# Rescheduling the streamed AdaLN weight rows around the first layer-norm boundary and the mLSTM output-gate projection

A Trainium2 kernel in Tile, reviewed for correctness before it was run.

## The reference

~~~python
import jax, jax.numpy as jnp
from jax import lax
import numpy as np
D_MODEL = 2048
BATCH = 1
SEQ = 256
DEPTH = 1
N_FOX_HEADS = 8
FOX_HEAD_DIM = D_MODEL // 16
FOX_WIDTH = N_FOX_HEADS * FOX_HEAD_DIM
N_MLSTM_HEADS = 4
MLSTM_V_DIM = D_MODEL // 8
MLSTM_QK_DIM = MLSTM_V_DIM // 2
MLSTM_WIDTH = N_MLSTM_HEADS * MLSTM_V_DIM
MLSTM_QK_WIDTH = N_MLSTM_HEADS * MLSTM_QK_DIM
MIX_WIDTH = FOX_WIDTH + MLSTM_WIDTH
CONV_WIDTH = 4
D_FF = ((8 * D_MODEL // 3 + 255) // 256) * 256
Q_BLOCK = 128
MLSTM_CHUNK = 64
N_ADA = 9
ALPHA = (2 * DEPTH) ** 0.25
BETA = (8 * DEPTH) ** -0.25
LN_EPS = 1e-5
COL_FOX_Q = 0
COL_FOX_K = COL_FOX_Q + FOX_WIDTH
COL_FOX_V = COL_FOX_K + FOX_WIDTH
COL_FOX_F = COL_FOX_V + FOX_WIDTH
COL_MLSTM_Q = COL_FOX_F + N_FOX_HEADS
COL_MLSTM_K = COL_MLSTM_Q + MLSTM_QK_WIDTH
COL_MLSTM_V = COL_MLSTM_K + MLSTM_QK_WIDTH
COL_MLSTM_I = COL_MLSTM_V + MLSTM_WIDTH
COL_MLSTM_F = COL_MLSTM_I + N_MLSTM_HEADS
COL_MLSTM_O = COL_MLSTM_F + N_MLSTM_HEADS
IN_WIDTH = COL_MLSTM_O + MLSTM_WIDTH
kernel_name = 'hymba_fox_mlstm_macaron_deepnorm_adaln'
def _layernorm(x, g=None, b=None):
    xf = x.astype(jnp.float32)
    mu = xf.mean(-1, keepdims=True)
    var = jnp.square(xf - mu).mean(-1, keepdims=True)
    y = (xf - mu) * lax.rsqrt(var + LN_EPS)
    if g is not None:
        y = y * g + b
    return y.astype(x.dtype)
def _modulate(x, shift, scale):
    return _layernorm(x) * (1 + scale) + shift
def _swiglu(h, w_in, w_out):
    gate, up = jnp.split(h @ w_in, 2, axis=-1)
    return (jax.nn.silu(gate) * up) @ w_out
def _fox_attention(q, k, v, log_f):
    B, S = q.shape[:2]
    scale = FOX_HEAD_DIM ** -0.5
    qh = jnp.swapaxes(q, 1, 2)
    kh = jnp.swapaxes(k, 1, 2)
    vh = jnp.swapaxes(v, 1, 2)
    F = jnp.cumsum(jnp.swapaxes(log_f, 1, 2), axis=-1)
    key_pos = jnp.arange(S)
    def block(i):
        start = i * Q_BLOCK
        qb = lax.dynamic_slice_in_dim(qh, start, Q_BLOCK, axis=2)
        Fq = lax.dynamic_slice_in_dim(F, start, Q_BLOCK, axis=2)
        logits = (jnp.einsum('bhqd,bhkd->bhqk', qb, kh).astype(jnp.float32) * scale
                  + Fq[..., :, None] - F[..., None, :])
        q_pos = start + jnp.arange(Q_BLOCK)
        mask = key_pos[None, :] <= q_pos[:, None]
        p = jax.nn.softmax(jnp.where(mask, logits, -jnp.inf), axis=-1).astype(vh.dtype)
        return jnp.einsum('bhqk,bhkd->bhqd', p, vh)
    out = lax.map(block, jnp.arange(S // Q_BLOCK))
    return jnp.transpose(out, (1, 0, 3, 2, 4)).reshape(B, S, FOX_WIDTH)
def _causal_dwconv(u, w, b):
    S = u.shape[1]
    up = jnp.pad(u, ((0, 0), (CONV_WIDTH - 1, 0), (0, 0)))
    return sum(w[j] * up[:, j:j + S] for j in range(CONV_WIDTH)) + b
def _mlstm(q, k, v, i_pre, log_f):
    B, S, H, dk = q.shape
    dv = v.shape[-1]
    L = MLSTM_CHUNK
    nc = S // L
    def chunks4(a):
        return jnp.transpose(a.reshape(B, nc, L, H, a.shape[-1]), (1, 0, 3, 2, 4))
    def chunks3(a):
        return jnp.transpose(a.reshape(B, nc, L, H), (1, 0, 3, 2))
    causal = jnp.tril(jnp.ones((L, L), dtype=bool))
    def step(carry, xs):
        C, n, m = carry
        qc, kc, vc, ic, fc = xs
        b = jnp.cumsum(fc, axis=-1)
        dlog = jnp.where(causal, b[..., :, None] - b[..., None, :] + ic[..., None, :], -jnp.inf)
        m_inter = b + m[..., None]
        m_t = jnp.maximum(m_inter, dlog.max(-1))
        s = jnp.einsum('bhtd,bhsd->bhts', qc, kc).astype(jnp.float32) * jnp.exp(dlog - m_t[..., None])
        inter = jnp.exp(m_inter - m_t)
        num = (inter[..., None] * jnp.einsum('bhtd,bhdv->bhtv', qc, C)
               + jnp.einsum('bhts,bhsv->bhtv', s, vc))
        den = inter * jnp.einsum('bhtd,bhd->bht', qc, n) + s.sum(-1)
        h = num / jnp.maximum(jnp.abs(den), jnp.exp(-m_t))[..., None]
        bL = b[..., -1]
        wlog = bL[..., None] - b + ic
        m_new = jnp.maximum(bL + m, wlog.max(-1))
        decay = jnp.exp(bL + m - m_new)
        wk = kc * jnp.exp(wlog - m_new[..., None])[..., None]
        C_new = decay[..., None, None] * C + jnp.einsum('bhsd,bhsv->bhdv', wk, vc)
        n_new = decay[..., None] * n + wk.sum(2)
        return (C_new, n_new, m_new), h
    init = (jnp.zeros((B, H, dk, dv), jnp.float32),
            jnp.zeros((B, H, dk), jnp.float32),
            jnp.zeros((B, H), jnp.float32))
    xs = (chunks4(q), chunks4(k), chunks4(v), chunks3(i_pre), chunks3(log_f))
    _, h = lax.scan(step, init, xs)
    return jnp.transpose(h, (1, 0, 3, 2, 4)).reshape(B, S, H, dv)
def _token_mixer(h, w_in, fox_f_bias, mlstm_conv_w, mlstm_conv_b, mlstm_i_bias,
                 mlstm_f_bias, mlstm_norm_g, w_out):
    B, S, _ = h.shape
    z = h @ w_in
    fq = z[..., COL_FOX_Q:COL_FOX_K].reshape(B, S, N_FOX_HEADS, FOX_HEAD_DIM)
    fk = z[..., COL_FOX_K:COL_FOX_V].reshape(B, S, N_FOX_HEADS, FOX_HEAD_DIM)
    fv = z[..., COL_FOX_V:COL_FOX_F].reshape(B, S, N_FOX_HEADS, FOX_HEAD_DIM)
    fox_logf = jax.nn.log_sigmoid((z[..., COL_FOX_F:COL_MLSTM_Q] + fox_f_bias).astype(jnp.float32))
    y_fox = _fox_attention(fq, fk, fv, fox_logf)
    qk = jax.nn.silu(_causal_dwconv(z[..., COL_MLSTM_Q:COL_MLSTM_V], mlstm_conv_w, mlstm_conv_b))
    mq = qk[..., :MLSTM_QK_WIDTH].reshape(B, S, N_MLSTM_HEADS, MLSTM_QK_DIM)
    mk = qk[..., MLSTM_QK_WIDTH:].reshape(B, S, N_MLSTM_HEADS, MLSTM_QK_DIM) * (MLSTM_QK_DIM ** -0.5)
    mv = z[..., COL_MLSTM_V:COL_MLSTM_I].reshape(B, S, N_MLSTM_HEADS, MLSTM_V_DIM)
    m_i = (z[..., COL_MLSTM_I:COL_MLSTM_F] + mlstm_i_bias).astype(jnp.float32)
    m_logf = jax.nn.log_sigmoid((z[..., COL_MLSTM_F:COL_MLSTM_O] + mlstm_f_bias).astype(jnp.float32))
    hm = _mlstm(mq, mk, mv, m_i, m_logf)
    hm = hm * lax.rsqrt(jnp.square(hm).mean(-1, keepdims=True) + LN_EPS)
    hm = hm * mlstm_norm_g.reshape(N_MLSTM_HEADS, MLSTM_V_DIM)
    o = jax.nn.sigmoid(z[..., COL_MLSTM_O:IN_WIDTH]).reshape(B, S, N_MLSTM_HEADS, MLSTM_V_DIM)
    y_mlstm = (o * hm).reshape(B, S, MLSTM_WIDTH).astype(h.dtype)
    y = jnp.concatenate([y_fox, y_mlstm], axis=-1)
    return y @ w_out
def _layer(x, c, w_ada, b_ada, ffn1_w_in, ffn1_w_out, ln1_g, ln1_b, w_in, fox_f_bias,
           mlstm_conv_w, mlstm_conv_b, mlstm_i_bias, mlstm_f_bias, mlstm_norm_g, w_out,
           ln2_g, ln2_b, ffn2_w_in, ffn2_w_out, ln3_g, ln3_b):
    ada = (jax.nn.silu(c) @ w_ada + b_ada)[:, None, :]
    sh1, sc1, g1, sh2, sc2, g2, sh3, sc3, g3 = jnp.split(ada, N_ADA, axis=-1)
    h = _swiglu(_modulate(x, sh1, sc1), ffn1_w_in, ffn1_w_out)
    x = _layernorm(ALPHA * x + 0.5 * (1 + g1) * h, ln1_g, ln1_b)
    h = _token_mixer(_modulate(x, sh2, sc2), w_in, fox_f_bias, mlstm_conv_w, mlstm_conv_b,
                     mlstm_i_bias, mlstm_f_bias, mlstm_norm_g, w_out)
    x = _layernorm(ALPHA * x + (1 + g2) * h, ln2_g, ln2_b)
    h = _swiglu(_modulate(x, sh3, sc3), ffn2_w_in, ffn2_w_out)
    x = _layernorm(ALPHA * x + 0.5 * (1 + g3) * h, ln3_g, ln3_b)
    return x
def setup_inputs(seed: int = 0) -> dict:
    key = jax.random.key(seed)
    ks = jax.random.split(key, 24)
    f32 = jnp.float32
    def nrm(k, shape, s):
        return jax.random.normal(k, shape, f32) * s
    D = D_MODEL
    return {
        'x': nrm(ks[0], (BATCH, SEQ, D), 1.0),
        'c': nrm(ks[1], (BATCH, D), 1.0),
        'w_ada': nrm(ks[2], (DEPTH, D, N_ADA * D), 0.1 * D ** -0.5),
        'b_ada': nrm(ks[3], (DEPTH, N_ADA * D), 0.01),
        'ffn1_w_in': nrm(ks[4], (DEPTH, D, 2 * D_FF), D ** -0.5),
        'ffn1_w_out': nrm(ks[5], (DEPTH, D_FF, D), BETA * D_FF ** -0.5),
        'ln1_g': 1.0 + nrm(ks[6], (DEPTH, D), 0.05),
        'ln1_b': nrm(ks[7], (DEPTH, D), 0.02),
        'w_in': nrm(ks[8], (DEPTH, D, IN_WIDTH), D ** -0.5),
        'fox_f_bias': jnp.linspace(1.0, 6.0, N_FOX_HEADS, dtype=f32)[None, :] + nrm(ks[9], (DEPTH, N_FOX_HEADS), 0.1),
        'mlstm_conv_w': nrm(ks[10], (DEPTH, CONV_WIDTH, 2 * MLSTM_QK_WIDTH), CONV_WIDTH ** -0.5),
        'mlstm_conv_b': nrm(ks[11], (DEPTH, 2 * MLSTM_QK_WIDTH), 0.02),
        'mlstm_i_bias': nrm(ks[12], (DEPTH, N_MLSTM_HEADS), 0.1),
        'mlstm_f_bias': jnp.linspace(3.0, 6.0, N_MLSTM_HEADS, dtype=f32)[None, :] + nrm(ks[13], (DEPTH, N_MLSTM_HEADS), 0.1),
        'mlstm_norm_g': 1.0 + nrm(ks[14], (DEPTH, MLSTM_WIDTH), 0.05),
        'w_out': nrm(ks[15], (DEPTH, MIX_WIDTH, D), BETA * MIX_WIDTH ** -0.5),
        'ln2_g': 1.0 + nrm(ks[16], (DEPTH, D), 0.05),
        'ln2_b': nrm(ks[17], (DEPTH, D), 0.02),
        'ffn2_w_in': nrm(ks[18], (DEPTH, D, 2 * D_FF), D ** -0.5),
        'ffn2_w_out': nrm(ks[19], (DEPTH, D_FF, D), BETA * D_FF ** -0.5),
        'ln3_g': 1.0 + nrm(ks[20], (DEPTH, D), 0.05),
        'ln3_b': nrm(ks[21], (DEPTH, D), 0.02),
    }
def reference(x, c, w_ada, b_ada, ffn1_w_in, ffn1_w_out, ln1_g, ln1_b, w_in, fox_f_bias,
              mlstm_conv_w, mlstm_conv_b, mlstm_i_bias, mlstm_f_bias, mlstm_norm_g, w_out,
              ln2_g, ln2_b, ffn2_w_in, ffn2_w_out, ln3_g, ln3_b):
    for l in range(DEPTH):
        x = _layer(x, c, w_ada[l], b_ada[l], ffn1_w_in[l], ffn1_w_out[l], ln1_g[l], ln1_b[l],
                   w_in[l], fox_f_bias[l], mlstm_conv_w[l], mlstm_conv_b[l], mlstm_i_bias[l],
                   mlstm_f_bias[l], mlstm_norm_g[l], w_out[l], ln2_g[l], ln2_b[l],
                   ffn2_w_in[l], ffn2_w_out[l], ln3_g[l], ln3_b[l])
    return x
_drawn_inputs = setup_inputs
def setup_inputs(seed=0):
    import zlib
    import numpy as np
    out = dict(_drawn_inputs(seed))
    spreads = {}
    factors = {'b_ada': 5.098,
     'mlstm_conv_b': 7.331,
     'mlstm_i_bias': 200.0,
     'mlstm_norm_g': 6.076,
     'ln2_b': 2.802,
     'ln3_b': 2.772}
    for name, (base, spread) in spreads.items():
        noise = np.random.default_rng([zlib.crc32(name.encode()), seed]).standard_normal(out[name].shape)
        drawn = base * np.exp(spread * noise) if base else spread * noise
        out[name] = __import__('jax').numpy.asarray(drawn.astype(out[name].dtype))
    for name, factor in factors.items():
        out[name] = (out[name] * factor).astype(out[name].dtype)
    return out
~~~

## The kernel before

This version passed the check below.

Parts that the change does not touch are left out, as marked.

~~~python
from contextlib import ExitStack, nullcontext
import concourse.bass as bass
import concourse.tile as tile
from concourse import mybir
from concourse._compat import with_exitstack
F32 = mybir.dt.float32
F32R = mybir.dt.float32r
AF = mybir.ActivationFunctionType
ALU = mybir.AluOpType
AX = mybir.AxisListType
PSUM = bass.MemoryType.PSUM
P = 128
T = 256
D = 2048
KD = D // P
DFF = 5632
KF = DFF // P
ALPHA = 2.0 ** 0.25
EPS = 1e-5
NFH = 8
NMH = 4
MV = 256
C_FQ, C_FK, C_FV = 0, 1024, 2048
C_MQ, C_MK, C_MV, C_MO = 3080, 3592, 4104, 5136
QK_SCALE = 128.0 ** -0.5
NEG = -1.0e30
# ... lines 27 to 45 left out
):
    nc = tc.nc
    V, S, G_, PE, SP = nc.vector, nc.scalar, nc.gpsimd, nc.tensor, nc.sync
    cst = ctx.enter_context(tc.tile_pool(name="cst", bufs=1))
    wp = ctx.enter_context(tc.tile_pool(name="wp", bufs=1))
    def gap(pool, nbytes, name):
        pool.tile([P, nbytes // 4], F32, tag=name, name=name)
    wp.tile([P, 4, 520], F32, tag="raw", bufs=3, name="raw_place")
    gap(wp, 320, "gap_hi")
    wp.tile([P, 1024], F32R, tag="hi", bufs=6, name="hi_place")
    wp.tile([P, 10], F32, tag="sums", bufs=4, name="sums_place")
    wp.tile([P, 2, 3], F32, tag="nm", bufs=4, name="nm_place")
    wp.tile([P, 1024], F32R, tag="lo", bufs=6, name="lo_place")
    ap = ctx.enter_context(tc.tile_pool(name="ap", bufs=1))
    sm = ctx.enter_context(tc.tile_pool(name="sm", bufs=2))
    pm = ctx.enter_context(tc.tile_pool(name="pm", bufs=5, space=PSUM))
    pa = ctx.enter_context(tc.tile_pool(name="pa", bufs=3, space=PSUM))
    def mm_tile(name):
        return pm.tile([P, 512], F32, tag="mm", name=name)
    def aux_tile(name):
        return pa.tile([P, 512], F32, tag="aux", name=name)
    ident = cst.tile([P, P], F32, name="ident")
# ... lines 68 to 70 left out
    tri = ap.tile([P, 2 * P], F32, tag="acc", name="tri")
# ... lines 72 to 74 left out
    trir = cst.tile([P, 2 * P], F32R, name="trir")
# ... lines 76 to 78 left out
    crow = ap.tile([KD, P], F32, tag="araw", bufs=3, name="crow")
    SP.dma_start(crow, c[0].rearrange("(k p) -> k p", p=P))
    res = cst.tile([P, 2, D], F32, name="res")
    for a in range(2):
        SP.dma_start(res[:, a, :], x[0, a * P:(a + 1) * P, :])
    csil = cst.tile([P, KD], F32, name="csil")
# ... lines 85 to 87 left out
    bcol = cst.tile([P, 9, KD], F32, name="bcol")
    mhalf = cst.tile([P, 8], F32, name="mhalf")
    G_.memset(mhalf, -0.5)
    def load_bcol():
        brow = ap.tile([72, 2, P], F32, tag="acc", name="brow")
# ... lines 93 to 99 left out
    gbias = cst.tile([P, 16], F32, name="gbias")
    hcol = cst.tile([P, 8, 6], F32, name="hcol")
    def load_mixer_smalls():
        hrow = ap.tile([6, 1024], F32, tag="acc", name="hrow")
# ... lines 104 to 117 left out
    scsh = cst.tile([P, 9, KD], F32, name="scsh")
    gate = cst.tile([P, D], F32, name="gate")
# ... lines 120 to 128 left out
    def ada_rows(acc, src, tag):
        for k in range(KD):
            raw = ap.tile([P, 1024], F32, tag="araw", bufs=3, name=f"ar{tag}_{k}")
# ... lines 132 to 134 left out
    def ada_sum(acc, tag):
        parts = [ap.tile([P, 1024], F32R, tag="araw", bufs=3, name=f"a{t}{tag}") for t in ("hi", "lo")]
# ... lines 137 to 144 left out
    def ada_pair(v, j):
        tag = f"{v}_{j}"
        acc = ap.tile([P, 1024], F32, tag="acc", name=f"acc{tag}")
# ... lines 148 to 161 left out
    def ada_gate(v, j, s):
        tag = f"{v}_{j}"
        c0 = v * D + j * 1024
        acc = ap.tile([P, 1024], F32, tag="acc", name=f"acc{tag}")
# ... lines 166 to 178 left out
    PAUSE, STARTED, ENDED = 1, 2, 3
    ada = {"left": [], "rows": None, "ends": None, "beside": 0, "done": 0, "owed": 0, "all": False}
    landing, step_no = [], [0]
    def add_landed(lag=0):
        while landing and landing[0][0] + lag <= step_no[0]:
            ada_acc(*landing.pop(0)[1:])
    def end_columns():
        if ada["ends"] and next(ada["ends"], 0) == 0:
            ada["ends"] = None
            ada["done"] += 1
    def next_row():
        if not ada["rows"]:
            if not ada["left"]:
# ... lines 192 to 200 left out
        return STARTED
    def pump(n, lag=1):
        step_no[0] += 1
        add_landed(lag - ada["all"])
# ... lines 205 to 217 left out
    def need(n):
        while ada["done"] < n:
# ... lines 220 to 222 left out
            else:
                next_row()
    def inv_root(dst, vv):
        G_.tensor_tensor(out=dst, in0=vv, in1=mhalf[:, :vv.shape[-1]], op=ALU.pow)
    def together(*gens):
        gens = list(gens)
        while gens:
            gens = [g for g in gens if next(g, 0) is None]
    def row_std(mv, rs, st, tag):
        V.bn_aggr(mv, st)
        yield
        V.tensor_scalar_add(mv[:, 1:2], mv[:, 1:2], EPS)
# ... lines 235 to 237 left out
    def small(n, tag, name):
        return (wp if tag == "sums" else sm).tile([P, n], F32, tag=tag, bufs=4, name=name)
    def stat_tile(tag):
        return sm.tile([P, 4, 6], F32, tag="st", bufs=6, name=f"st_{tag}")
# ... lines 242 to 248 left out
    def modulate_both(v, j, rs, xT):
        xf = npool.tile([P, 4, T], F32, tag="xf", name=f"xf{ntag()}")
# ... lines 251 to 270 left out
    def modulate_tile(v, a, k0, nk, rs, xT, xs=None, mean=None):
        ts_ = slice(a * P, (a + 1) * P)
        n = npool.tile([P, nk * P], F32, tag="n", bufs=2, name=f"n_{ntag()}")
        r = res[:, a, k0 * P:(k0 + nk) * P]
        if mean is not None:
            V.tensor_scalar(out=n, in0=r, scalar1=mean, scalar2=rs[:, 0:1], op0=ALU.add, op1=ALU.mult)
        else:
            S.activation(n, r, AF.Identity, bias=rs[:, 1:2], scale=rs[:, 0:1])
        tp = aux_tile(f"tp{ntag()}")
        tpv = tp.rearrange("p (k t) -> p k t", k=4)
        for q in range(nk):
            PE.transpose(tpv[:, q, :], n[:, q * P:(q + 1) * P], ident)
        yield
        xf = npool.tile([P, nk, P], F32, tag="xf" if xs is None else "xe", bufs=2 if xs is None else 6,
                        name=f"xf{ntag()}")
        for q in range(nk):
            k = k0 + q
            if q % 2 and (a or xs is None):
                V.tensor_scalar(out=xf[:, q, :], in0=tpv[:, q, :], scalar1=scsh[:, v + 1, k:k + 1],
                                scalar2=scsh[:, v, k:k + 1], op0=ALU.mult, op1=ALU.add)
            else:
                S.activation(xf[:, q, :], tpv[:, q, :], AF.Identity,
                             bias=scsh[:, v, k:k + 1], scale=scsh[:, v + 1, k:k + 1])
            if xs is not None:
                xs[a, k] = xf[:, q, :]
        yield
        hi, lo = (x[:, k0:k0 + nk, ts_] for x in xT)
        S.copy(hi, xf)
        yield V.tensor_tensor(out=lo, in0=xf, in1=hi.bitcast(F32), op=ALU.subtract)
    def new_xT(tag):
        return (xp.tile([P, KD, T], F32R, name=f"xhi_{tag}"), xp.tile([P, KD, T], F32R, name=f"xlo_{tag}"))
# ... lines 302 to 304 left out
    def load_w(src, nk, w, name, place=None, copies=()):
        raw = wp.tile([P, nk, w], F32, tag="raw", bufs=3, name=f"raw_{name}")
        SP.dma_start(raw, src.rearrange("(k p) n -> p k n", p=P))
        h = nk // 2 if nk * w <= 2048 else nk // 4
        for q in range(nk // h):
            if place:
# ... lines 311 to 315 left out
            hi = wp.tile([P, h, w], F32R, tag="hi", bufs=6, name=f"hi_{name}{q}")
            lo = wp.tile([P, h, w], F32R, tag="lo", bufs=6, name=f"lo_{name}{q}")
# ... lines 318 to 321 left out
    def mm3(o, ah, al, bh, bl, start, stop):
        PE.matmul(o, ah, bh, start=start, stop=False)
        PE.matmul(o, ah, bl, start=False, stop=False)
        return PE.matmul(o, al, bh, start=False, stop=stop)
    def cols_form_a(src, c0, outs, xT, name, npump, halves=(0, 1), copies=()):
        xhi, xlo = xT
        for kh in halves:
            for k8, hi, lo in load_w(src[kh * 1024:(kh + 1) * 1024, c0:c0 + 256], 8, 256, f"{name}_{kh}",
                                     copies=copies if kh else ()):
                k = kh * 8 + k8
                for f in range(2):
                    fs = slice(f * P, (f + 1) * P)
                    mm3(outs[f], hi[:, fs], lo[:, fs], xhi[:, k, :], xlo[:, k, :],
                        k == 8 * halves[0], k == 8 * halves[-1] + 7)
            npump()
    def ffn_in(w, xT, hT, j0, tag, npump):
        for j in range(j0, DFF // 256):
            ps = [mm_tile(f"gu_{tag}{j}_{f}") for f in range(2)]
            for gu in range(2):
                cols_form_a(w, gu * DFF + j * 256, [p[:, gu * T:(gu + 1) * T] for p in ps], xT,
                            f"{tag}i{j}_{gu}", npump)
            for f in range(2):
                sg = sm.tile([P, T], F32, tag="sg", bufs=2, name=f"sg_{tag}{j}_{f}")
                S.activation(sg, ps[f][:, :T], AF.Silu)
                V.tensor_tensor(out=hT[:, 2 * j + f, :], in0=sg, in1=ps[f][:, T:], op=ALU.mult)
    def out_proj(w, rows, nk, tag, npump, finish, before=None, turn=0, nheld=3, spare=None):
        st = [stat_tile(f"{tag}{a}") for a in range(2)]
        col = 0
        late = []
# ... lines 351 to 356 left out
        for width in (1024, 512, 512):
            nb, kn = width // 512, 2048 // width
            nu = nk // kn
            ps = {(a, b): mm_tile(f"o_{tag}{col}{a}{b}") for b in range(nb) for a in range(2)}
            lastg = col + width == D
            held, kept, last, half = [], [], [], {}
            def products(a, args, k0=turn, k1=(turn - 1) % nk, outs=ps, c=0, w=512):
                ts_ = slice(a * P, (a + 1) * P)
                for k, hh, hl, hi, lo in args:
                    for b in range(nb):
                        bs = slice(b * 512 + c, b * 512 + c + w)
                        mm = mm3(outs[a, b][:, c:c + w], hh[:, ts_], hl[:, ts_], hi[:, bs], lo[:, bs],
                                 k == k0, k == k1)
                return mm
            def last_products(a):
# ... lines 372 to 376 left out
                with tc.issue_after(last[0].ins) if a else nullcontext():
                    products(a, body, k0, None)
                    products(a, end, None, ends[1], w=256)
                    last.append(products(a, end, *ends, outs=half, c=256, w=256))
            def add_up(a, ps=ps, col=col, bs=range(nb), half=half):
                for b in bs:
                    c0 = col + b * 512
                    cs = slice(c0, c0 + 512)
# ... lines 385 to 389 left out
                    if half:
# ... lines 391 to 394 left out
                        yield
                    V.bn_stats(st[a][:, c0 // 512, :], r)
                    yield
            for i in range(nu):
# ... lines 399 to 408 left out
                for kk, hi, lo in load_w(w[u * kn * P:(u + 1) * kn * P, col:col + width], kn, width,
                                         f"{tag}o{col}_{u}", place):
                    arg = (u * kn + kk, *hs[kk], hi, lo)
                    if keep:
                        products(0, [arg])
                        kept.append(arg)
                    elif lastg and i >= nu - nheld or not lastg and i == nu - 1:
                        held.append(arg)
                    else:
                        for a in range(2):
                            products(a, [arg])
                if not lastg and i == nu - 1:
                    late += [add_up(a, bs=(b,)) for b in range(nb) for a in range(2)]
                    products(0, held)
                    catch_up(2)
                    products(1, held)
                elif nu > 4:
                    catch_up(2)
                elif not lastg:
                    catch_up(3)
                if not lastg or i < nu - 4:
                    npump()
            if lastg:
                catch_up(99)
                add_landed()
                finish(last_products, add_up, st)
            else:
                col += width
    def ln_params(g, b, tag):
        lg = lnp.tile([P, D], F32, tag="lg", name=f"lg_{tag}")
        lb = lnp.tile([P, D], F32, tag="lb", name=f"lb_{tag}")
        SP.dma_start(lg, g.to_broadcast([P, D]))
        SP.dma_start(lb, b.to_broadcast([P, D]))
        return lg, lb
    def ln_affine(a, rs, mv, lgb, sums, sq):
        for h in range(2):
            cs = slice(h * (D // 2), (h + 1) * (D // 2))
            r = res[:, a, cs]
            V.scalar_tensor_tensor(out=r, in0=r, scalar=mv[:, 0:1], in1=lgb[0][:, cs],
                                   op0=ALU.subtract, op1=ALU.mult)
            yield
        for i, (c0, c1) in enumerate(((0, 512), (512, 1280), (1280, 2048))):
            r = res[:, a, c0:c1]
            V.scalar_tensor_tensor(out=r, in0=r, scalar=rs, in1=lgb[1][:, c0:c1], op0=ALU.mult, op1=ALU.add,
                                   accum_out=sums[:, i:i + 1])
            if i == 0:
# ... lines 455 to 460 left out
        yield
        V.tensor_scalar(out=s[5], in0=s[0], scalar1=s[1], scalar2=-1.0 / D, op0=ALU.add, op1=ALU.mult)
        yield
        V.tensor_scalar(out=s[3], in0=s[0], scalar1=-3.0, scalar2=s[1], op0=ALU.mult, op1=ALU.add)
        yield
        V.tensor_scalar(out=s[2], in0=s[3], scalar1=s[3], scalar2=-1.0 / D ** 2, op0=ALU.mult, op1=ALU.mult)
        yield
        V.tensor_scalar(out=s[6], in0=s[7], scalar1=s[2], scalar2=EPS, op0=ALU.add, op1=ALU.add)
        yield
        V.tensor_tensor(out=s[6], in0=s[6], in1=s[8], op=ALU.add)
        yield 1
        G_.tensor_tensor(out=s[6], in0=s[6], in1=s[9], op=ALU.add)
        inv_root(out_[:, 0:1], s[6])
        G_.tensor_tensor(out=out_[:, 1:2], in0=s[5], in1=out_[:, 0:1], op=ALU.mult)
        yield
    def boundary(products, add_up, st, lgb, v, tag, xT, entry, nk):
        mv, rs, sums, mr = ([small(n, t, f"{t}_{tag}{a}") for a in range(2)]
                            for n, t in ((2, "mv"), (1, "rs"), (10, "sums"), (2, "mr")))
        xs = {}
        sq = ap.tile([P, 1024], F32, tag="araw", bufs=3, name=f"sq_{tag}")
        with tc.manual_schedule(engines={mybir.EngineType.DVE}):
            products(0)
            products(1)
            for _ in add_up(0):
                pass
            together(row_std(mv[0], rs[0], st[0], f"{tag}a0"))
            aff = [ln_affine(a, rs[a], mv[a], lgb, sums[a], sq) for a in range(2)]
            lns = [ln_stats(mr[a], sums[a], f"{tag}m{a}") for a in range(2)]
            for _ in aff[0]:
                pass
            together(lns[0])
            together(lns[0])
            m = [[modulate_tile(v, a, k, 2, mr[a], xT, xs if k < 6 else None, None if a + k else sums[0][:, 5:6]) for k in range(0, 8, 2)]
                 + [modulate_tile(v, a, k, 2, mr[a], xT) for k in range(8, nk, 2)] for a in range(2)]
            m0, m1 = m
            next(m0[0])
            next(m0[1])
            for _ in add_up(1):
                pass
            together(row_std(mv[1], rs[1], st[1], f"{tag}a1"))
            next(m0[0])
            next(aff[1])
# ... lines 503 to 512 left out
            together(lns[1])
            next(m1[0])
            next(m1[1])
            next(m1[0])
            next(m1[2])
            next(m1[1])
            next(m1[2])
            for i in range(3, len(m0)):
                next(m0[i])
                next(m1[i])
                next(m0[i])
                next(m1[i])
                if i == 3:
                    for b in (m0[2], *m1[:3]):
                        next(b)
                for b in (m0[i], m1[i]):
                    next(entry, None)
                    last = next(b)
        return last, mr, xs
    def to_out(products, add_up, st, lgb):
        mv, rs = ([small(n, t, f"{t}_last{a}") for a in range(2)] for n, t in ((2, "mv"), (1, "rs")))
        with tc.manual_schedule(engines={mybir.EngineType.DVE}):
            products(0)
            products(1)
            def first(a, j):
                r = res[:, a, j * 1024:(j + 1) * 1024]
                V.scalar_tensor_tensor(out=r, in0=r, scalar=mv[a][:, 0:1], in1=lgb[0][:, j * 1024:(j + 1) * 1024],
                                       op0=ALU.subtract, op1=ALU.mult)
            def second(a, c0, c1):
                r = res[:, a, c0:c1]
                V.scalar_tensor_tensor(out=r, in0=r, scalar=rs[a], in1=lgb[1][:, c0:c1], op0=ALU.mult, op1=ALU.add)
                SP.dma_start(out[0, a * P:(a + 1) * P, c0:c1], r)
            for a in range(2):
                for _ in add_up(a):
                    pass
                together(row_std(mv[a], rs[a], st[a], f"last{a}"))
                for j in range(2):
                    first(a, j)
                for j in range(3):
                    second(a, j * 512, (j + 1) * 512)
                for j in range(2):
                    second(a, 1536 + j * 256, 1792 + j * 256)
    def cols_1024(raws, xs, split_, load, ps, xT, npump, u0, u1, before=None):
        for a in range(2):
            for u, raw in enumerate(raws):
                for q in range(2):
                    k = 2 * u + q
                    for b in range(2):
                        PE.matmul(ps[a, b], xs[a, k], raw(q, b), start=k == 2 * u0, stop=False)
        if raws:
            npump()
        for u in range(u0 + len(raws), u1):
            if before:
                before(u)
            for k, hi, lo in split_.get(u) or load(u):
                outs = [(ps[a, b], slice(a * P, (a + 1) * P), slice(b * 512, (b + 1) * 512))
                        for a in range(2) for b in range(2)]
                if raws and k == 2 * (u0 + len(raws)):
                    for xs_, w in ((xT[0], hi), (xT[1], hi), (xT[0], lo)):
                        for o, ts_, bs in outs:
                            PE.matmul(o, xs_[:, k, ts_], w[:, bs], start=False, stop=False)
                    continue
                for o, ts_, bs in outs:
                    mm3(o, xT[0][:, k, ts_], xT[1][:, k, ts_], hi[:, bs], lo[:, bs],
                        k == 2 * u0, k == 2 * u1 - 1)
            if not raws or u < u1 - 1:
                npump()
    def entry_of(load, got, u0, u1):
        for u in range(u0, u1):
            got[u] = []
            for item in load(u):
                got[u].append(item)
                yield
    R_F, R_IN, R_OUT, R_MX, R_A, R_B = 1.25, 1.2, 1.1, 1.5, 1.2, .6
    NP = 2
    right = dict(side="right")
    def at(rate):
        return lambda: pump(rate)
    hp = tc.alloc_tile_pool(name="hp1", bufs=1)
    hT = Rows([8, 8, 4, KF - 20], lambda i, n: hp.tile([P, n, T], F32, tag=f"hT{i}", name=f"hT1_{i}"))
    h0 = [hp.tile([P, 2, T], F32R, name=f"h0_{i}") for i in range(2)]
    xp = tc.alloc_tile_pool(name="xp1", bufs=1, **right)
    npool = tc.alloc_tile_pool(name="np1", bufs=1, **right)
    xT = new_xT("f1")
    W1 = ffn1_w_in[0]
    def first_ada(j, ws=iter(())):
        src = pair_cols(0, j)
        if j % 2:
            acc = ap.tile([P, 2, 512], F32, tag="acc", name=f"acc0_{j}")
        else:
            acc = gate[:, :1024].rearrange("p (v n) -> p v n", v=2)
        for kk in range(8):
            if kk in (2, 5, 7):
                raws = []
                for h in range(2):
                    k = 2 * kk + h
                    raw = ap.tile([P, 2, 512], F32, tag="araw", bufs=3, name=f"ar0_{j}_{k}")
                    SP.dma_start(raw, src[k * P:(k + 1) * P])
                    raws.append(raw)
            else:
                raw = wp.tile([P, 2, 2, 512], F32, tag="raw", bufs=3, name=f"ar0_{j}_{kk}")
                for h in range(2):
                    k = 2 * kk + h
                    SP.dma_start(raw[:, h], src[k * P:(k + 1) * P])
                raws = [raw[:, h] for h in range(2)]
            with behind(modulated[0]):
                for h in range(2):
                    k = 2 * kk + h
                    if k < KD - 1:
                        ada_acc(acc, raws[h], k)
                    else:
                        for b in range(2):
                            bs = slice(b * 256, (b + 1) * 256)
                            ada_acc(acc[:, :, bs], raws[h][:, :, bs], k)
            if kk == 5:
                mb = modulate_both(0, j, rs0, xT)
# ... lines 629 to 653 left out
    def ada_stream():
        rows = []
        for r in range(3 * KD + 2):
# ... lines 657 to 659 left out
            if r < 3 * KD:
                j, k = 1 + r // KD, r % KD
                if k == 0:
                    sums0[j] = (ap.tile([P, 2, 512], F32, tag="acc", name=f"acc0_{j}") if j % 2 else
                                gate[:, :1024].rearrange("p (v n) -> p v n", v=2))
                raw = ap.tile([P, 2, 512], F32, tag="araw", bufs=3, name=f"ar0_{j}_{k}")
# ... lines 666 to 677 left out
    NS = 12
# ... lines 679 to 687 left out
    def first_in(j, n, i, ws, middle=None):
        gu, q = i % 2, i // 2
        f0 = 2 * NS * gu + 4 * q
        old = held.pop(i, None)
        pss = old or [mm_tile(f"s{j}_{i}_{b}") for b in range(2)]
        hold = n == NS - 1 and j < 3
        first, last = old is None, 4 * j + 3
        ws = list(ws)
        for h in range(2):
            if h and middle:
                middle()
            for k, hi, lo in ws:
                for b, ps in enumerate(pss):
                    fs = slice((2 * b + h) * P, (2 * b + h + 1) * P)
                    mm = mm3(ps[:, h * T:(h + 1) * T], hi[:, fs], lo[:, fs], xT[0][:, k, :], xT[1][:, k, :],
                             first and h == 0 and k == 4 * j, not hold and h == 1 and k == last)
        if hold:
            held[i] = pss
# ... lines 706 to 725 left out
    def first_ws():
        raw = wp.tile([P, 4, 512], F32, tag="raw", bufs=3, name="raw_first")
        for k in range(4):
            SP.dma_start(raw[:, k, :], W1[k * P:(k + 1) * P, :512])
        parts = [[wp.tile([P, 2, 512], F32R, tag=t, bufs=6, name=f"{t}_first{h}") for h in range(2)]
# ... lines 731 to 747 left out
    for a in range(2):
        xs = small(10, "sums", f"sums_x{a}")
        G_.memset(xs[:, 3:4], EPS)
        pinned(S.activation(sq, res[:, a, :], AF.Identity, accum_out=xs[:, 0:1]))
        pinned(S.mul(xs[:, 1:2], xs[:, 0:1], -1.0 / D))
        pinned(S.activation(sq, res[:, a, :], AF.Square, bias=xs[:, 1:2], accum_out=xs[:, 2:3]))
        pinned(S.activation(mvx[a][:, 1:2], xs[:, 2:3], AF.Identity, bias=xs[:, 3:4], scale=1.0 / D))
        inv_root(rs0[a][:, 0:1], mvx[a][:, 1:2])
        G_.tensor_tensor(out=rs0[a][:, 1:2], in0=xs[:, 1:2], in1=rs0[a][:, 0:1], op=ALU.mult)
    for i in range(8):
        next(fa)
# ... lines 759 to 766 left out
    for j in range(4):
        for n, i in enumerate(order_of(j)):
# ... lines 769 to 783 left out
            with behind(fence0[-1] if second else None):
                fence0.append(first_in(j, n, i, w, (lambda: columns0(j + 1)) if n == 10 and j < 3 else None))
            if j == 3 and n > 2:
                pump(R_F)
    npool.release()
    ffn_in(W1, xT, hT, NS, "f1", at(R_IN))
    xp.release()
    lnp = tc.alloc_tile_pool(name="ln1", bufs=1, **right)
    lgb = ln_params(ln1_g, ln1_b, "1")
    for t in ("hhi", "hlo"):
        lnp.tile([P, 2, T], F32R, tag=t, bufs=6, name=f"{t}_place")
    gap(lnp, 320, "gap_h")
    need(2)
    W = w_in[0]
    def mo_raw(u):
        raw = wp.tile([P, 2, 1024], F32, tag="raw", bufs=3, name=f"raw_mo{u}")
        SP.dma_start(raw, W[u * 256:(u + 1) * 256, C_MO:C_MO + 1024].rearrange("(k p) n -> p k n", p=P))
        return lambda q, b: raw[:, q, b * 512:(b + 1) * 512]
    def mo_load(u):
        for k, hi, lo in load_w(W[u * 256:(u + 1) * 256, C_MO:C_MO + 1024], 2, 1024, f"mo_{u}"):
            yield 2 * u + k, hi, lo
    ent = {}
    def finish1(products, add_up, st):
        need(6)
        hp.release()
        ent["xp"] = tc.alloc_tile_pool(name="xp2", bufs=1)
        gap(ent["xp"], 640, "gap_x")
        ent["np"] = tc.alloc_tile_pool(name="np2", bufs=1)
        ent["f"] = (products, add_up, st)
    def h_rows(k):
        if first:
            hhi, hlo = first.pop()
        else:
            hhi = lnp.tile([P, 2, T], F32R, tag="hhi", bufs=6, name=f"hh{ntag()}")
            hlo = lnp.tile([P, 2, T], F32R, tag="hlo", bufs=6, name=f"hl{ntag()}")
# ... lines 819 to 821 left out
    def spare_of(hp, hT, h0, tag):
        def spare():
            ws = [hp.tile([P, 4, 512], F32R, tag=f"hT{i}", name=f"kept{tag}{i}") for i in range(2)]
            hs = hp.tile([P, 4, T], F32R, tag="hT2", name=f"kept{tag}2")
            free = [h0, (hs[:, 0:2, :], hs[:, 2:4, :])]
            def rows_(k):
                hi, lo = free.pop(0)
                split(hT[:, k:k + 2, :], hi, lo)
                return [(hi[:, q, :], lo[:, q, :]) for q in range(2)]
            return lambda k: (ws[0][:, k, :], ws[1][:, k, :]), rows_
        return spare
    out_proj(ffn1_w_out[0], h_rows, KF, "f1", at(R_OUT), finish1, spare=spare_of(hp, hT, h0, "1"))
    xp, npool = ent["xp"], ent["np"]
    xT = new_xT("mx")
    raws = [mo_raw(u) for u in range(3)]
    mow = {}
    fence, _, xs = boundary(*ent["f"], lgb, 3, "1", xT, entry_of(mo_load, mow, 3, 6), KD)
    lnp.release()
    mps = {(a, b): mm_tile(f"mo{a}{b}") for a in range(2) for b in range(2)}
    with tc.issue_after(fence.ins):
        cols_1024(raws, xs, mow, mo_load, mps, xT, at(R_MX), 0, 8)
    npool.release()
    xhi, xlo = xT
    mx = tc.alloc_tile_pool(name="mx", bufs=1, **right)
    yF = mx.tile([P, NFH, T], F32, tag="yF", name="yF")
    def m_tile(name, dt=F32):
        return mx.tile([P, 2, MV + 2], dt, tag="m", bufs=9, name=name)
    yM = [m_tile(f"yM{h}") for h in range(NMH)]
    og = [m_tile(f"og{h}") for h in range(NMH)]
    mask2 = mx.tile([P, 2 * P], F32, name="mask2")
    G_.memset(mask2, 0.0)
    G_.affine_select(out=mask2[:, P:], in_=mask2[:, P:], compare_op=ALU.is_ge, fill=NEG, base=0,
                     pattern=[[-1, P]], channel_multiplier=1)
    side = []
    done = set()
    def advance(n):
        for g in list(side):
# ... lines 859 to 863 left out
            else:
                n -= got is not True
    def until(names):
        while not done.issuperset(names):
            advance(NP)
    def step():
        pump(R_MX, 2)
        advance(NP)
    def wait(names):
        while not done.issuperset(names):
            yield True
    def cols_form_b(c0, col, ws, use, name):
# ... lines 876 to 878 left out
        for u in range(4):
            for k4, hi, lo in load_w(W[u * 512:(u + 1) * 512, c0 + col:c0 + col + cb[-1]], 4, cb[-1],
                                     f"{name}{col}_{u}", copies=copies if u else ()):
                k = u * 4 + k4
                for a in range(2):
                    ts_ = slice(a * P, (a + 1) * P)
                    for b in range(len(ws)):
                        bs = slice(cb[b], cb[b + 1])
                        mm3(ps[a, b][:, :ws[b]], xhi[:, k, ts_], xlo[:, k, ts_], hi[:, bs], lo[:, bs],
                            k == 0, k == KD - 1)
            step()
        for b in range(len(ws)):
            for a in range(2):
                use(col + cb[b], a, ps[a, b], ws[b])
    def log_sigmoid(dst, src):
        ab = sm.tile([P, 2, 12], F32, tag="ab", bufs=1, name="ab")
# ... lines 895 to 899 left out
    def cumsum_col(dst, lf, n, tag):
        ps = aux_tile(f"cc_{tag}")
        PE.matmul(ps[:, 0:n], triu1[:, :P], lf[:, 0, :], start=True, stop=True)
        PE.matmul(ps[:, n:2 * n], ones, lf[:, 0, :], start=True, stop=False)
        PE.matmul(ps[:, n:2 * n], triu1[:, :P], lf[:, 1, :], start=False, stop=True)
        V.tensor_copy(dst, ps[:, :2 * n].rearrange("p (a n) -> p a n", a=2))
    def form_a_pair(ca, cb, name):
# ... lines 907 to 911 left out
    gz = mx.tile([P, 2, 16], F32, name="gz")
# ... lines 913 to 918 left out
    lg = mx.tile([P, 2, 12], F32, name="lg")
    ccol = mx.tile([P, 2, 12], F32, name="ccol")
    fcol, mcol = ccol[:, :, 0:8], ccol[:, :, 8:12]
    frows = mx.tile([P, 3 * P], F32R, name="frows")
    grows = mx.tile([P, T], F32R, name="grows")
    lg2 = mx.tile([P, 2, 40], F32, name="lg2")
    for t in (frows.bitcast(F32), grows.bitcast(F32), lg2):
        G_.memset(t, 0.0)
    rowsel = mx.tile([P, 8], F32R, name="rowsel")
# ... lines 928 to 930 left out
    def fox_head(qs, h):
        yield from wait(["gates"])
        lps = aux_tile(f"lps{h}")
        s = mx.tile([P, 3 * P], F32, tag="s", bufs=2, name=f"s{h}")
        nm = wp.tile([P, 2, 3], F32, tag="nm", bufs=4, name=f"nm{h}")
        PE.matmul(lps[:, :3 * P], row_of(h), frows, start=True, stop=False)
        for qt in range(2):
            cs = slice(qt * P, P + qt * T)
            PE.matmul(lps[:, cs], qs[:, 0, qt * P:(qt + 1) * P], qs[:, 1, :P * (qt + 1)],
                      start=False, stop=qt == 1)
        for qt in range(2):
            cs = slice(qt * P, P + qt * T)
            nk = P * (qt + 1)
            V.scalar_tensor_tensor(out=s[:, cs], in0=lps[:, cs], scalar=fcol[:, qt, h:h + 1],
                                   in1=mask2[:, T - nk:], op0=ALU.add, op1=ALU.add)
            V.tensor_reduce(out=nm[:, qt, 0:1], in_=s[:, cs], axis=AX.X, op=ALU.max, negate=True)
            S.activation(s[:, cs], s[:, cs], AF.Exp, bias=nm[:, qt, 0:1], accum_out=nm[:, qt, 1:2])
# ... lines 948 to 956 left out
        if h in (2, 3):
            pT = mx.tile([P, 2, T + 4], F32, tag="u", bufs=2, name=f"pT{h}").rearrange("p a t -> p (a t)")
        else:
            pT = mx.tile([P, 3 * P], F32, tag="pT", bufs=2, name=f"pT{h}")
# ... lines 961 to 964 left out
        yps = aux_tile(f"yps{h}")
        PE.matmul(yps[:, :T], yF[:, h, :P], pT[:, :T], start=True, stop=False)
        PE.matmul(yps[:, P:T], yF[:, h, P:], pT[:, T:3 * P], start=False, stop=True)
        S.copy(yF[:, h, :], yps[:, :T])
        done.add(f"row{h}")
# ... lines 970 to 979 left out
    acol = mx.tile([P, 2, 4], F32, name="acol")
    nacol = mx.tile([P, 2, 4], F32, name="nacol")
    em = mx.tile([P, 2, 4], F32, name="em")
    gp = [mx.tile([4, P + T], F32, name=f"gp{i}") for i in range(2)]
    def gates():
# ... lines 985 to 988 left out
        for i in (0, 32):
            V.tensor_copy(lg2[:, :, i:i + 8], lg[:, :, 0:8])
        PE.matmul(ps[:40, :T], lg2[:, 0, :], triu1, start=True, stop=False)
        PE.matmul(ps[:40, P:T], lg2[:, 1, :], triu1[:, :P], start=False, stop=True)
        S.mul(frows[:40, P:], ps[:40, :T], -1.0)
        low = frows[32:40, P:]
# ... lines 995 to 1035 left out
    ss = mx.tile([P, 2, NMH], F32, name="ss")
    def hm(h):
        return yM[h][:, :, :MV]
    def mlstm_head(o, h):
# ... lines 1040 to 1043 left out
        dm = mx.tile([P, T + P], F32, tag="dm", bufs=2, name=f"dm{h}")
# ... lines 1045 to 1056 left out
        for tt in range(2):
            PE.matmul(nps[tt][:, :MV + 1], dm[:, tt * P:(tt + 1) * P], yM[h][:, 0, :MV + 1],
                      start=True, stop=tt == 0)
        PE.matmul(nps[1][:, :MV + 1], dm[:, T:], yM[h][:, 1, :MV + 1], start=False, stop=True)
        for tt in range(2):
            dn = sm.tile([P, 2], F32, tag="dn", bufs=4, name=f"dn{h}{tt}")
# ... lines 1063 to 1070 left out
    rr = mx.tile([P, 8], F32, name="rr")
# ... lines 1072 to 1098 left out
    table = sm.tile([P, 1], F32, tag="table", bufs=1, name="table")
# ... lines 1100 to 1108 left out
    def new_qk(name, before):
        until(before)
        return mx.tile([P, 2, T], F32, tag="qk", bufs=4, name=name)
    for j in range(2):
# ... lines 1113 to 1116 left out
        for i in range(2):
            u = mx.tile([P, 2, T + 4], F32, tag="u", bufs=2, name=f"u_{j}_{i}")
# ... lines 1119 to 1137 left out
    lnp = tc.alloc_tile_pool(name="ln2", bufs=1)
# ... lines 1139 to 1146 left out
    yhi, ylo = (lnp.tile([P, NFH, T], F32R, name=f"y{i}") for i in ("hi", "lo"))
# ... lines 1148 to 1156 left out
    def gu_raw(u):
        raw = wp.tile([P, 2, 2, 512], F32, tag="raw", bufs=3, name=f"raw_gu{u}")
# ... lines 1159 to 1162 left out
    def gu_load(u):
        raw = gu_raw(u)
        for k in range(2):
            hi = wp.tile([P, 1024], F32R, tag="hi", bufs=6, name=f"hi_gu{u}{k}")
            lo = wp.tile([P, 1024], F32R, tag="lo", bufs=6, name=f"lo_gu{u}{k}")
# ... lines 1168 to 1170 left out
    def finish2(products, add_up, st):
        mx.release()
        ent["xp"] = tc.alloc_tile_pool(name="xp3", bufs=1, **right)
        ent["np"] = tc.alloc_tile_pool(name="np3", bufs=1, **right)
        ent["f"] = (products, add_up, st)
    def spare2():
        los = [mx.tile([P, 512], F32R, tag="qk", bufs=4, name=f"lo_kept{k}") for k in range(4)]
        his = mx.tile([P, 4, 512], F32R, tag="yF", name="hi_kept")
# ... lines 1179 to 1190 left out
    hp = tc.alloc_tile_pool(name="hp2", bufs=1)
    hT = Rows([8, 8, 4, KF - 20], lambda i, n: hp.tile([P, n, T], F32, tag=f"hT{i}", name=f"hT2_{i}"))
    h1 = [hp.tile([P, 2, T], F32R, name=f"h1_{i}") for i in range(2)]
    first.append(h1)
    npool = tc.alloc_tile_pool(name="np4", bufs=1, **right)
# ... lines 1196 to 1236 left out
    for j in range(2, 10):
# ... lines 1238 to 1244 left out
        for f in range(2):
# ... lines 1246 to 1249 left out
            sg = sm.tile([P, T], F32, tag="sg", bufs=2, name=f"sgf{i}")
# ... lines 1251 to 1256 left out
    lnp = tc.alloc_tile_pool(name="ln3", bufs=1, **right)
    lgb = ln_params(ln3_g, ln3_b, "3")
    for t in ("hhi", "hlo"):
        lnp.tile([P, 2, T], F32R, tag=t, bufs=6, name=f"{t}_place")
    gap(lnp, 320, "gap_h")
    def finish3(products, add_up, st):
        to_out(products, add_up, st, lgb)
    out_proj(ffn2_w_out[0], h_rows, KF, "f2", at(R_B), finish3, spare=spare_of(hp, hT, h1, "2"))
    hp.release()
    lnp.release()
_INS = ['x', 'c', 'w_ada', 'b_ada', 'ffn1_w_in', 'ffn1_w_out', 'ln1_g', 'ln1_b', 'w_in', 'fox_f_bias',
        'mlstm_conv_w', 'mlstm_conv_b', 'mlstm_i_bias', 'mlstm_f_bias', 'mlstm_norm_g', 'w_out',
        'ln2_g', 'ln2_b', 'ffn2_w_in', 'ffn2_w_out', 'ln3_g', 'ln3_b']
_OUTS = [((1, 256, 2048), 'float32')]
def kernel(**inputs):
# ... lines 1272 to 1278 left out
    for name in _INS:
        a = _np.ascontiguousarray(inputs[name])
        arrays[f"in_{name}_dram"] = a
        args.append(nc.dram_tensor(f"in_{name}_dram", a.shape, _mybir.dt.from_np(a.dtype), kind="ExternalInput").ap())
    for i, (shape, dtype) in enumerate(_OUTS):
        dt = _mybir.dt.from_np(_np.dtype(dtype))
        args.append(nc.dram_tensor(f"out_{i}_dram", shape, dt, kind="ExternalOutput").ap())
# ... lines 1286 to 1290 left out
~~~

## The change

The AdaLN weight rows are streamed in the background while the main matmuls run. This version starts two of those rows before the first boundary, so that their transfers overlap the layer norm, and accumulates them at a chosen point of the boundary's hand-ordered Vector sequence. The output-gate projection then pumps on a hand-written list of rates, with a longer lag and the pump after every weight unit, so the total row credit stays the same. The second boundary keeps its old behaviour through the default `nrows=0`.

~~~diff
--- before.py
+++ after.py
@@ -472,13 +472,15 @@
         G_.tensor_tensor(out=s[6], in0=s[6], in1=s[9], op=ALU.add)
         inv_root(out_[:, 0:1], s[6])
         G_.tensor_tensor(out=out_[:, 1:2], in0=s[5], in1=out_[:, 0:1], op=ALU.mult)
         yield
-    def boundary(products, add_up, st, lgb, v, tag, xT, entry, nk):
+    def boundary(products, add_up, st, lgb, v, tag, xT, entry, nk, nrows=0):
         mv, rs, sums, mr = ([small(n, t, f"{t}_{tag}{a}") for a in range(2)]
                             for n, t in ((2, "mv"), (1, "rs"), (10, "sums"), (2, "mr")))
         xs = {}
         sq = ap.tile([P, 1024], F32, tag="araw", bufs=3, name=f"sq_{tag}")
+        for _ in range(nrows):
+            next_row()
         with tc.manual_schedule(engines={mybir.EngineType.DVE}):
             products(0)
             products(1)
             for _ in add_up(0):
@@ -524,8 +526,10 @@
                 next(m1[i])
                 if i == 3:
                     for b in (m0[2], *m1[:3]):
                         next(b)
+                    if nrows:
+                        add_landed()
                 for b in (m0[i], m1[i]):
                     next(entry, None)
                     last = next(b)
         return last, mr, xs
@@ -558,26 +562,23 @@
                 for q in range(2):
                     k = 2 * u + q
                     for b in range(2):
                         PE.matmul(ps[a, b], xs[a, k], raw(q, b), start=k == 2 * u0, stop=False)
-        if raws:
-            npump()
         for u in range(u0 + len(raws), u1):
             if before:
                 before(u)
             for k, hi, lo in split_.get(u) or load(u):
                 outs = [(ps[a, b], slice(a * P, (a + 1) * P), slice(b * 512, (b + 1) * 512))
                         for a in range(2) for b in range(2)]
                 if raws and k == 2 * (u0 + len(raws)):
-                    for xs_, w in ((xT[0], hi), (xT[1], hi), (xT[0], lo)):
+                    for x, w in ((xT[0], hi), (xT[1], hi), (xT[0], lo)):
                         for o, ts_, bs in outs:
-                            PE.matmul(o, xs_[:, k, ts_], w[:, bs], start=False, stop=False)
+                            PE.matmul(o, x[:, k, ts_], w[:, bs], start=False, stop=False)
                     continue
                 for o, ts_, bs in outs:
                     mm3(o, xT[0][:, k, ts_], xT[1][:, k, ts_], hi[:, bs], lo[:, bs],
                         k == 2 * u0, k == 2 * u1 - 1)
-            if not raws or u < u1 - 1:
-                npump()
+            npump()
     def entry_of(load, got, u0, u1):
         for u in range(u0, u1):
             got[u] = []
             for item in load(u):
@@ -834,13 +835,14 @@
     xp, npool = ent["xp"], ent["np"]
     xT = new_xT("mx")
     raws = [mo_raw(u) for u in range(3)]
     mow = {}
-    fence, _, xs = boundary(*ent["f"], lgb, 3, "1", xT, entry_of(mo_load, mow, 3, 6), KD)
+    fence, _, xs = boundary(*ent["f"], lgb, 3, "1", xT, entry_of(mo_load, mow, 3, 6), KD, 2)
     lnp.release()
     mps = {(a, b): mm_tile(f"mo{a}{b}") for a in range(2) for b in range(2)}
     with tc.issue_after(fence.ins):
-        cols_1024(raws, xs, mow, mo_load, mps, xT, at(R_MX), 0, 8)
+        mo_rows = iter((0, 0, 2, 2, R_MX))
+        cols_1024(raws, xs, mow, mo_load, mps, xT, lambda: pump(next(mo_rows), 2), 0, 8)
     npool.release()
     xhi, xlo = xT
     mx = tc.alloc_tile_pool(name="mx", bufs=1, **right)
     yF = mx.tile([P, NFH, T], F32, tag="yF", name="yF")
~~~

## The check

The check is the build for the chip, then a run in the instruction-level simulator with its race detector on. The run must end, and the outputs must be finite and agree with the reference within bounds. The ways it can end:

A. it passes
B. a data race: two accesses to the same memory (SBUF, PSUM or DRAM) that nothing orders, a PSUM bank conflict among them
C. a semaphore race: a wait that different increments can meet, or an increment or clear that is not ordered with a wait and can change what the wait sees
D. deadlock or hang: instructions wait on each other for ever, whether the build finds the cycle, the simulator stops, or the run times out
E. NaN or inf turns up in an output or on the way
F. wrong values: finite, but they differ from the reference by more than the check allows
G. a read of memory that was never written or still holds another tile's data, or an access out of bounds
H. the build refuses the kernel: no space, an operand or instruction that the hardware rules do not allow, or a check of the builder such as low-precision accumulation
I. the chip stops the program with an error

## The review, before the run

**`araw` slots in the boundary (most exposed).** The tag has `bufs=3`.
- `sq` is requested first, but a slot is taken at the first write. The two row DMAs therefore come first and `sq` third, when `ln_affine` writes it. That is 2 + 1 = 3 tiles.
- This fits only if no older row is still unaccumulated. `out_proj` calls `add_landed()` with lag 0 just before `finish(...)`, which empties `landing`. `need(6)` then returns once the sixth job is done.
- If one older row stayed open, `sq` would wait for an accumulation that comes later in the manual Vector order than the statistics needing `sq`. That would be a build deadlock. The hidden bodies of `need` and `next_row` are the only place this could hide.

**Job position.** There are about 9·1.25 + 40·1.2 + 40·1.1 ≈ 103 row credits before the boundary, and six jobs need 96 rows.
- The seventh job is therefore at most about seven rows in. Two more do not reach its 16th row, so `ada_sum` does not claim `araw` tiles here.
- `gate` is not rewritten before `add_up` reads the old gate. Column steps start only after the last row of a job, which the two rows do not reach, and the boundary never calls `end_columns`.

**Accumulation inside the manual block.** At `i == 3`, `add_landed()` uses lag 0. `step_no` has not moved since the rows started, so both are accumulated. Besides the earlier Vector work, each accumulation waits for its own DMA, whose slot came from rows accumulated earlier in the code. The `acc` slot (one buffer) belongs either to the same job or to a finished one. No cycle appears.

**Entry loads.** `mo_load(3..5)` still waits for raw slots that the PE frees after `xs` for k < 6. All six `xs` pairs are produced before the first `next(entry, None)`. The new accumulations sit between them and depend on neither.

**Pump count.** `raws` has 3 entries and `u1` is 8, so u = 3..7 gives five calls, and `mo_rows` has five values. No `StopIteration` occurs. Row credit: 2 + 0 + 0 + 2 + 2 + 1.5 = 7.5, equal to the old 5 × 1.5.

**Lag 2 with rates 2, 2.** The third pump starts C and D, the fourth starts E, and F is started only at the fifth. C and D are added only at the fifth.
- In code order at most three rows are open on three slots, and F's DMA waits for C's accumulation, which stands before it.
- In strict program order no loop closes through unit 7: its load and split stand before the fifth pump, which first accumulates C and then starts F.
- This stretch is outside `manual_schedule`. Unit 7's load uses tag `raw` and may go ahead of F, and C's accumulation needs no later row's DMA. `issue_after(fence.ins)` only places instructions of the fence's engine behind the fence. The result is a delay, not a deadlock.

**Other callers of `cols_1024`.** With raws present the call count is unchanged as long as at least one loaded unit follows, with each call one unit later. Without raws it is the same as before. `need` still completes whatever must be ready.

**Rename `xs_` to `x`.** `x` is local to `cols_1024`. The kernel argument `x` is not used there, so nothing is shadowed harmfully.

**PSUM and matmul flags.** The `start` and `stop` expressions are untouched and the matmul order is the same. `mps` still takes four of five `mm` slots.

**Ordering.** The new DMAs and accumulations use ordinary tracked tiles, so their semaphores are generated. The Trainium skill's page "DMA: Bandwidth & Descriptors" says data is safe only at the full completion count, and no hand-written wait here shortcuts that.

**Numerics.** Rows are accumulated in the same k order into the same `acc`, so the values should be unchanged. Nothing is read before it is written.

**Least trust:** the two `next_row()` calls beside `sq` on three `araw` slots, then the three open rows in the fourth pump.

A 86%, B 1%, C 1%, D 7%, E 1%, F 2%, G 1%, H 1%, I 0%

Forecast: A

## The result

The version passed the check. It also gave the right result on a Trainium2 chip.

## An earlier try

An earlier version of this change deadlocked:

~~~text
DeadlockException: Deadlock detected!
Tile raw_mo_3_8297 (needed by I-8298, InstDMACopy from kernel.py::307) is waiting for a slot of tag 'raw' of pool 'wp' (bufs=3); all of that tag's slots are held by raw_mo0_8033, raw_mo1_8035, raw_mo2_8037.
Tile sq_1_8047 (needed by I-8178, InstActivation from kernel.py::456) is waiting for a slot of tag 'araw' of pool 'ap' (bufs=3); all of that tag's slots are held by ar6_0_6_8048, ar6_0_7_8050, ar6_0_8_8052.
If the tiles on a line above must be live at the same time, raise bufs= for their tag or give some of them another tag.
  line 1288, in kernel: with _tile.TileContext(nc) as tc:
~~~

From that version to this one:

~~~diff
--- before.py
+++ after.py
@@ -830,23 +830,23 @@
                 split(hT[:, k:k + 2, :], hi, lo)
                 return [(hi[:, q, :], lo[:, q, :]) for q in range(2)]
             return lambda k: (ws[0][:, k, :], ws[1][:, k, :]), rows_
         return spare
     out_proj(ffn1_w_out[0], h_rows, KF, "f1", at(R_OUT), finish1, spare=spare_of(hp, hT, h0, "1"))
     xp, npool = ent["xp"], ent["np"]
     xT = new_xT("mx")
     raws = [mo_raw(u) for u in range(3)]
     mow = {}
-    fence, _, xs = boundary(*ent["f"], lgb, 3, "1", xT, entry_of(mo_load, mow, 3, 6), KD, 3)
+    fence, _, xs = boundary(*ent["f"], lgb, 3, "1", xT, entry_of(mo_load, mow, 3, 6), KD, 2)
     lnp.release()
     mps = {(a, b): mm_tile(f"mo{a}{b}") for a in range(2) for b in range(2)}
     with tc.issue_after(fence.ins):
-        mo_rows = iter((0, 0, 2, 1, R_MX))
+        mo_rows = iter((0, 0, 2, 2, R_MX))
         cols_1024(raws, xs, mow, mo_load, mps, xT, lambda: pump(next(mo_rows), 2), 0, 8)
     npool.release()
     xhi, xlo = xT
     mx = tc.alloc_tile_pool(name="mx", bufs=1, **right)
     yF = mx.tile([P, NFH, T], F32, tag="yF", name="yF")
     def m_tile(name, dt=F32):
         return mx.tile([P, 2, MV + 2], dt, tag="m", bufs=9, name=name)
     yM = [m_tile(f"yM{h}") for h in range(NMH)]
     og = [m_tile(f"og{h}") for h in range(NMH)]
~~~

## Which parts matter

Each of these was run through the same check:

- the change without its part at lines 481 to 481 (from `with tc.manual_schedule(engines={mybir.EngineType.DVE}):`) of the kernel before: passed the check
- the change without its part at lines 571 to 573 (from `for xs_, w in ((xT[0], hi), (xT[1], hi), (xT[0], lo)):`) of the kernel before: passed the check

## Why

**The slots of `araw`.** Tag `araw` has three slots, and `sq` and the streamed rows share them. In code order, `boundary` first calls `ap.tile(...)` for `sq`, which takes no slot yet. Then `for _ in range(nrows): next_row()` starts the row DMAs, which do take slots. Later `sq` is first written inside `ln_affine`. Only after that, at `i == 3`, does `add_landed()` accumulate the rows and free their slots.

With `nrows` at 2, two rows and `sq` make three. Nothing has to be freed before `sq` is written.

**The earlier try.** It differs in two places only: `KD, 3)` instead of `KD, 2)`, and the list `(0, 0, 2, 1, R_MX)`. The waiter is `sq_1_8047`, at an activation from line 456, just below `if i == 0:` in `ln_affine`. The holders are `ar6_0_6_8048`, `ar6_0_7_8050` and `ar6_0_8_8052`.

By the name pattern `ar{tag}_{k}` these are rows 6, 7 and 8 of job 6_0, three consecutive rows for the three calls. Their release stands later in code than the write that waits. `manual_schedule` fixes the Vector order, so an accumulation on that engine cannot move ahead of the statistics that need the sums. The body of `ada_acc` is left out, so its engine is inferred.

The other line of the message is consistent with being downstream. `raw_mo_3_8297`, asked for by the first `next(entry, None)`, comes later in code than the three `mo_raw` loads that hold tag `raw`. Their readers, the matmuls in `cols_1024`, come later still and need `xs`. `xs` needs the statistics that need `sq`.

**No older row is open.** In the earlier try all three slots belonged to rows 6, 7 and 8, so no older row held one at the deadlock. The code before `boundary` is the same in both versions. `out_proj` calls `add_landed()` just before `finish(...)`. An older open row would turn 2 + 1 into 4 (not run).

**The rows stay inside one job.** Rows 6 and 7 are far from row 15, so `ada_sum` does not ask for its own two `araw` tiles here. That the passing version starts these two rows is inferred from the earlier try.

**The pump list.** `raws` has three entries and `u1` is 8, so u runs from 3 to 7: five calls, five values. A shorter list would stop the build with `StopIteration` (not run). The row credit is 2 + 0 + 0 + 2 + 2 + 1.5 = 7.5, equal to the old 5 × 1.5 and to the earlier try's 3 + 0 + 0 + 2 + 1 + 1.5.

**The parts left out.** Without the two `next_row()` calls the change passes. They are an early start, not a condition for right values, and `add_landed()` then has nothing from them to add. Without the rename of `xs_` to `x` it also passes, so the rename is neutral. The move of `npump()`, the list and the `add_landed()` at `i == 3` were not taken out singly.

**Values.** The matmul order and the `start`/`stop` flags are unchanged. `landing.pop(0)` adds rows in the order in which they stand in `landing`; the line that appends them is left out.

**Not settled.** With lag 2, the third and fourth pumps may leave three rows open on three slots for a while. This depends on `ada["all"]` and on the omitted part of `pump`. The pass shows it does not block; it does not show whether a DMA waits there. No run shows a time.

## On a chip

The version also gave the right result on a Trainium2 chip, which agrees with the simulator pass. Whether the early rows really hide their transfer time behind the layer norm is not shown by anything above.

## The review in hindsight

The forecast was right. The step that decided it was the count under `araw`: "The two row DMAs therefore come first and `sq` third, when `ln_affine` writes it. That is 2 + 1 = 3 tiles." It used the first write, not the `tile()` call, to place `sq`. The review also said that one more open row would be "a build deadlock"; the earlier try with three rows failed in that way, with `sq_1_8047` waiting on three rows. The first of the two places named as least trusted was the one where that try broke.

The job estimate, "at most about seven rows in", fits the row numbers 6 to 8 in the message.

One real gap: "C and D are added only at the fifth" takes the lag as 2. The visible line is `add_landed(lag - ada["all"])`, so with `ada["all"]` set the lag is 1. C and D would then be added at the fourth pump, at the `add_landed` call that stands ahead of the omitted rest of `pump`. The state of that flag should have been left open. The conclusion, a delay at worst, does not depend on it.

## What to carry to other kernels

When prefetches are started ahead of a hand-ordered stretch, count every tile that takes a slot of their tag before the point that frees them, placing each tile at its first write. Here two rows plus one scratch tile fit three slots, and a third row left the scratch tile waiting on accumulations placed later in the fixed order. When pump calls are replaced by a hand-written list, count the calls against the list and compare the total with the old one.
